# A change to a kernel

A Trainium2 kernel in Tile for eight cores. Each change is traced through the code before it is run; then its result is given, and at the end why.

## The inputs

From the reference program:

~~~python
D_MODEL = 1024
BATCH = 1
SEQ = 1024
DEPTH = 1
DN_HEAD_DIM = 128
DN_WIDTH = D_MODEL // 2
DN_HEADS = DN_WIDTH // DN_HEAD_DIM
SHORT_CONV = 4
GLA_VAL_DIM = 128
GLA_WIDTH = D_MODEL - DN_WIDTH
GLA_HEADS = GLA_WIDTH // GLA_VAL_DIM
GLA_KEY_DIM = GLA_VAL_DIM // 2
GLA_GATE_RANK = 16
GLA_TAU = 16.0
MIX_WIDTH = DN_WIDTH + GLA_WIDTH
IN_SPLITS = (DN_WIDTH, DN_WIDTH, DN_WIDTH, DN_WIDTH, DN_HEADS, DN_HEADS,
             GLA_HEADS * GLA_KEY_DIM, GLA_HEADS * GLA_KEY_DIM, GLA_WIDTH, GLA_WIDTH, GLA_GATE_RANK)
IN_WIDTH = sum(IN_SPLITS)
CHUNK = 64
D_FF = 2816
FFN_CONV = 3
ALPHA = (2.0 * DEPTH) ** 0.25
BETA_INIT = (8.0 * DEPTH) ** -0.25
EPS = 1e-6
kernel_name = "hybrid_deltanet_gla_convffn_deepnorm_adaln"
_first_inputs = setup_float32
_narrow_inputs = setup_float32
~~~

The reference program's inputs, by name, type and shape, before any split over the cores:

~~~text
x: bfloat16 [1, 1024, 1024]
c: bfloat16 [1, 1024]
ln0_g: bfloat16 [1024]
ln0_b: bfloat16 [1024]
w_ada: bfloat16 [1, 1024, 6144]
b_ada: bfloat16 [1, 6144]
w_in: bfloat16 [1, 1024, 3608]
dn_conv: bfloat16 [1, 4, 1536]
dn_a_log: bfloat16 [1, 4]
dn_dt_bias: bfloat16 [1, 4]
dn_norm_g: bfloat16 [1, 128]
gla_w_gate2: bfloat16 [1, 16, 256]
gla_b_gate: bfloat16 [1, 256]
gla_norm_g: bfloat16 [1, 128]
w_o: bfloat16 [1, 1024, 1024]
ln1_g: bfloat16 [1, 1024]
ln1_b: bfloat16 [1, 1024]
ffn_w_up: bfloat16 [1, 1024, 5632]
ffn_conv: bfloat16 [1, 3, 5632]
ffn_conv_b: bfloat16 [1, 5632]
ffn_w_down: bfloat16 [1, 2816, 1024]
ln2_g: bfloat16 [1, 1024]
ln2_b: bfloat16 [1, 1024]
~~~

## The kernel

This version passes the check below. Parts that the changes do not touch are left out, as marked.

~~~python
import numpy as np
import ml_dtypes
import concourse.bass as bass
from concourse import mybir
from concourse.libnrt import PhysicalAddress, get_dma_mask_from_physical, logical_to_physical_core_id
BF = mybir.dt.bfloat16
F32 = mybir.dt.float32
AF = mybir.ActivationFunctionType
ALU = mybir.AluOpType
AX = mybir.AxisListType
GROUPS = [list(range(8))]
ALPHA = 2.0 ** 0.25
EPS = 1e-6
NFF = 22
def input_shard_spec():
    r8 = ("core_a", "core_b", "hbm")
    hd = ("core_b", "hbm")
    return {
        "c": (None, r8),
        "w_ada": (None, r8, None),
        "dn_a_log": (None, hd),
        "gla_w_gate2": (None, None, hd),
        "gla_b_gate": (None, hd),
    }
LIMIT = 206 * 1024
LIFE = {
    "cf": (0, 1), "sumB": (4, 4), "xxx": (0, 0), "st": (0, 0), "mv": (0, 0), "hst": (0, 0), "lnv": (0, 0), "rs": (0, 0), "th": (0, 0), "sumA": (0, 0), "t8": (0, 0), "hTh": (0, 1), "rhs2": (0, 2), "brow": (0, 1), "yd": (0, 1), "spd": (0, 1), "junk2": (4, 4), "tb": (4, 5), "sso": (4, 4), "ft": (4, 4), "ftl": (4, 4), "st2": (7, 7), "y2": (7, 7),  "id0": (0, 9), "dum": (0, 0), "acs": (0, 0), "cb": (0, 7), "wupA": (0, 6), "wupB": (1, 6), "wdn": (5, 7), "wo": (4, 5),
    "r0T": (0, 5), "zg": (3, 4), "g2b": (0, 9), "b2b": (0, 9), "gtb": (0, 9),
    "wada": (0, 3), "xs": (0, 0), "xh": (0, 0), "xn": (0, 0), "xnh": (0, 0), "xr": (0, 4), "hT": (0, 3),
    "v1": (0, 0), "v2": (0, 0), "v3": (0, 4), "wqkv": (0, 1), "wgqk": (0, 3), "wzvg": (0, 3), "wgt": (0, 0),
    "ng": (0, 3), "diag": (0, 3), "gT": (0, 1), "ya": (0, 0), "sp": (0, 1), "laU": (0, 1), "dec": (0, 1),
    "dinc": (0, 3), "dstr": (0, 2), "E1": (0, 1), "E2": (0, 3), "E3": (0, 3), "E4": (0, 3), "pre": (0, 3),
    "KT": (1, 3), "QT": (1, 3), "K": (1, 3), "Q": (1, 3), "V": (1, 3), "vg": (0, 4), "sz": (0, 1),
    "qdm": (0, 3), "qd": (0, 4), "qg": (0, 4), "kdm": (0, 3), "gkT": (0, 3), "gkd": (0, 3), "gat": (0, 4),
    "Sx": (1, 4), "gS": (1, 3), "gSb": (1, 4), "sq": (1, 2), "sqT": (1, 2), "szv": (0, 3), "ez": (3, 3), "orow": (3, 4), "dfT": (3, 4), "gSin": (2, 4), "rxg": (2, 4), "kd": (1, 3), "vk": (1, 3), "deG": (1, 3),
    "N": (2, 2), "att": (2, 4), "SP": (3, 4), "rx": (3, 4), "Sin": (2, 4), "junk": (4, 4), "oz": (4, 4),
    "send": (4, 4), "recv": (2, 5), "oT": (4, 5), "dgt": (0, 0),
    "vv": (5, 5), "ony": (5, 5), "mean": (5, 5), "msq": (5, 5), "var": (5, 5), "rstd": (5, 5), "xc": (5, 5), "xt": (5, 6),
    "h1": (5, 6), "x1T": (5, 7), "act": (6, 7), "x1": (7, 7), "y2": (7, 7), "fin": (7, 8), "allo": (6, 8),
    "X4": (2, 3), "u": (3, 4), "nw": (3, 3), "AT": (3, 3), "QeT": (3, 4), "QPT": (3, 4),
}
def _consts():
    i = np.arange(128)
    r, c = i[:, None], i[None, :]
    up = (r <= c).astype(np.float32)
    gt = (r > c).astype(np.float32)
    one = np.ones((128, 128), np.float32)
    mid = np.broadcast_to((r <= 63), (128, 128)).astype(np.float32)
    f32 = np.concatenate(
        [up, gt, one, -(up - mid) / 16.0, -up / 16.0, -gt / 16.0], axis=1
    ).astype(np.float32)
    ident = np.eye(128, dtype=np.float32)
    def bd(k):
        return ((r // k) == (c // k)).astype(np.float32)
    masks = [ident, up, (r < c).astype(np.float32), bd(8)]
    for k in (8, 16, 32, 64):
        masks.append(-(bd(2 * k) - bd(k)) * up)
    b16 = np.concatenate(masks, axis=1).astype(ml_dtypes.bfloat16)
    fl = np.zeros((8, 128, 2), np.float32)
    for p in range(8):
        fl[p, :, 0] = 1.0 if p >= 4 else 0.0
        fl[p, :, 1] = 1.0 if p > 0 else 0.0
    return f32, b16, fl
def _route(arm, src, dst):
    base = arm.logical - arm.logical % 8
    a, b = (logical_to_physical_core_id(base + r, arm.pa.node_id) for r in (src, dst))
    p = PhysicalAddress.from_phys(b)
    return p.pnc, arm.pa.rid, get_dma_mask_from_physical(a, b)
def kernel(tc, ins, outs):
    nc = tc.nc
# ... lines 71 to 74 left out
    fl_d = nc.inline_tensor(flnp, name="cflag")
    pid = nc.partition_id()
    s = pid // 4
    h = pid % 4
    x = ins["x"][0]
    w_in = ins["w_in"][0].rearrange("(k p) n -> p k n", p=128)
    with tc.sbuf_pool(name="pers", bufs=1) as P, tc.psum_pool(name="ps", bufs=4) as PP:
        placed = []
        def ps(dt=F32, tag="mm"):
            return PP.tile([128, 2048 // (4 if dt == F32 else 2)], dt, name=tag, tag=tag)
        def pf(dt=F32):
            return ps(dt, "fl")
        def sb(name, shape, dt=BF, life=None):
            b, d = life or LIFE.get(name, (0, 9))
            n = 1
            for v_ in shape[1:]:
                n *= v_
            n = -(-n * (4 if dt == F32 else 2) // 64) * 64
            off = 0
            for o_, sz_, b_, d_ in sorted(placed):
                if b <= d_ and b_ <= d and off + n > o_ and o_ + sz_ > off:
                    off = o_ + sz_
            assert off + n <= LIMIT, (name, off, n, sorted(placed))
            placed.append((off, n, b, d))
            return P.tile(shape, dt, name=name, offset=off)
# ... lines 100 to 103 left out
        U, LG, ONE = cf[:, 0:128], cf[:, 128:256], cf[:, 256:384]
        UMU = cf[:, 384:640]
# ... lines 106 to 109 left out
        epst = sb("epst", [128, 1], F32)
        wupA = sb("wupA", [128, 4, 5632])
        wupB = sb("wupB", [128, 4, 5632])
        wdn = sb("wdn", [128, NFF, 1024])
        wo = sb("wo", [128, 8, 1024])
        r0T = sb("r0T", [128, 8, 160])
        zg = sb("zg", [128, 4, 2, 128])
# ... lines 117 to 121 left out
        def after(inst, others):
            inst = getattr(inst, "ins", inst)
            for o_ in others:
                tc.add_manual_dep(inst, getattr(o_, "ins", o_).name, mybir.DependencyInfo(mybir.DependencyClass.NoSync, mybir.DependencyReason.DATA), reason="table order")
        def table(name, others):
            after(nc.scalar.preload_act_table_set(name), others)
        exps, silus = [], []
        table("natural_log_exp_and_others", [])
        wada = sb("wadaA", [128, 2048], life=(0, 0))
        wadaB = sb("wada", [128, 4096])
        ccol = sb("ccol", [128, 1])
        xs = sb("xs", [128, 4, 1024])
        xh = sb("xh", [5, 1024])
        v1 = sb("v1", [64, 128])
        v1b = sb("v1b", [108, 128], life=(0, 0))
        v2 = sb("v2", [88, 128])
        v3 = sb("v3", [44, 128])
        wqkv = sb("wqkv", [128, 3, 8, 128])
        wgqk = sb("wgqk", [128, 8, 128])
        wzvg = sb("wzvg", [128, 8, 384])
        wgt = sb("wgt", [128, 8, 24])
# ... lines 143 to 146 left out
        ng = sb("ng", [128, 2, 128])
        q1, q2 = nc.sync, nc.scalar
        def rows(name):
            return ins[name].rearrange("o (j p) -> (o j) p", p=128) if len(ins[name].shape) == 2 else ins[name].rearrange("(j p) -> j p", p=128)
        nc.gpsimd.memset(halfm[:], -0.5)
# ... lines 152 to 166 left out
        q1.dma_start(out=xh[0:3, :], in_=x[509:512, :])
        q1.dma_start(out=xh[3:5, :], in_=x[bass.ds((pid * 128 + 1022) % 1024, 2), :])
        for c in range(2):
            q1.dma_start(out=xs[:, c, :], in_=x[bass.ds(s * 512 + c * 128, 128), :])
        q1.dma_start(out=wada[:, 0:2048], in_=ins["w_ada"][0][:, 0:2048])
# ... lines 172 to 176 left out
        q2.dma_start(out=ident, in_=id_d[:, :])
        def warm(n, src=None):
            pt = pf()
            for _ in range(n):
                nc.tensor.matmul(pt[:], dum[:, 0:128], dum[:] if src is None else src, start=True, stop=True)
# ... lines 182 to 186 left out
        with tc.manual_schedule(engines={mybir.EngineType.PE, mybir.EngineType.DVE, mybir.EngineType.Activation}):
# ... lines 188 to 193 left out
            xn = sb("xn", [128, 4, 1024])
            xnh = sb("xnh", [5, 1024])
# ... lines 196 to 200 left out
            lnv = sb("lnv", [128, 4], F32)
            def act_stats(src, n, mean, ssq, sm):
                nc.scalar.activation(acs[0:n, :], src, AF.Identity, accum_out=sm)
                nc.scalar.activation(mean, sm, AF.Copy, scale=-1.0 / 1024)
                nc.scalar.activation(acs[0:n, :], src, AF.Square, bias=mean, accum_out=ssq)
# ... lines 206 to 208 left out
            nc.gpsimd.tensor_scalar(xnh[:], xh[:], hst[:, 0:1], hst[:, 4:5], op0=ALU.add, op1=ALU.mult)
            def ada(j0, j1, name, gate, gate2=None):
                n = j1 - j0
                pt = ps()
                for j in range(j0, j1):
                    nc.tensor.matmul(pt[:, j - j0:j - j0 + 1], (wada if j < 16 else wadaB)[:, (j % 16 if j < 16 else j - 16) * 128:(j % 16 if j < 16 else j - 16) * 128 + 128], cond[:], start=True, stop=True)
                mine = sb("mine" + name, [128, n], F32, life=(0, 5))
                every = sb("every" + name, [128, 8, n], F32, life=(0, 5))
                nc.vector.tensor_copy(mine[:], pt[:, 0:n])
                if gate2 is not None:
                    nc.vector.tensor_copy(gate2, mine[:, 0:1])
                with tc.collective(replica_groups=GROUPS, shared_outs=[every[:]], sems=1) as cc:
                    cc.remote_dma_broadcast_einops(every[:], mine[:], remote_sem=cc.sems[0], repeat="R p f -> S p R f")
                    if gate is not None:
                        nc.gpsimd.tensor_copy(gate, mine[:, 0:1])
                    cc.wait_inc(cc.sems[0], 16, acquire=[every[:]])
                return every
            for c in range(2):
# ... lines 227 to 260 left out
            for c in range(2):
                nc.vector.tensor_scalar(xn[:, c, :], xs[:, c, :], mv[:, c, 0:1], rs[:, c:c + 1], op0=ALU.subtract, op1=ALU.mult)
            act_stats(xs[:, 3, :], 128, mv[:, 3, 0:1], mv[:, 3, 1:2], lnv[:, 3:4])
            nc.scalar.activation(lnv[:, 2:3], mv[:, 2, 1:2], AF.Ln, bias=epst[:])
            nc.scalar.activation(rs[:, 2:3], lnv[:, 2:3], AF.Exp, scale=-0.5)
            nc.vector.tensor_scalar(xn[:, 2, :], xs[:, 2, :], mv[:, 2, 0:1], rs[:, 2:3], op0=ALU.subtract, op1=ALU.mult)
            nc.scalar.activation(lnv[:, 3:4], mv[:, 3, 1:2], AF.Ln, scale=1.0 / 1024, bias=epst[:])
            nc.scalar.activation(rs[:, 3:4], lnv[:, 3:4], AF.Exp, scale=-0.5)
            ptk = [ps(BF) for _ in range(4)]
            pwm = pf()
            def trn(c):
                for k in range(8):
                    nc.tensor.transpose(ptk[k // 2][:, (k % 2) * 512 + c * 128:(k % 2) * 512 + (c + 1) * 128], xn[:, c, k * 128:(k + 1) * 128], ident)
            trn(0)
            trn(1)
            for _ in range(2):
                nc.tensor.matmul(pwm[:], dum[:, 0:128], xn[:, 1, 0:512], start=True, stop=True)
            trn(2)
            nc.vector.tensor_scalar(xn[:, 3, :], xs[:, 3, :], mv[:, 3, 0:1], rs[:, 3:4], op0=ALU.add, op1=ALU.mult)
            trn(3)
            pcv2 = pf(BF)
            nc.tensor.transpose(pcv2[:, 0:108], v1b[:], ident[0:108, 0:108])
            nc.tensor.transpose(pcv2[:, 128:216], v2[:], ident[0:88, 0:88])
            pth = pf(BF)
            pth3 = pth[:, 0:64].rearrange("p (k f) -> p k f", f=8)
            for k in range(8):
                nc.tensor.transpose(pth3[:, k, 0:5], xnh[:, k * 128:(k + 1) * 128], ident[0:5, 0:5])
            sumA = sb("sumA", [128, 16], F32)
            nc.vector.tensor_reduce(sumA[:], evA[:].rearrange("p r j -> p j r"), axis=AX.X, op=ALU.add)
# ... lines 290 to 299 left out
            nc.vector.tensor_copy(cv1[:, 64:124], pcv2[:, 0:60])
            hT = sb("hT", [128, 8, 512])
            hTh = sb("hTh", [128, 8, 4])
            def bc8(ap, n):
                return ap.unsqueeze(2).to_broadcast((128, 8, n))
            for k in range(8):
                if k in (0, 3, 6):
                    nc.scalar.activation(hT[:, k, :], ptk[k // 2][:, (k % 2) * 512:(k % 2) * 512 + 512], AF.Identity, bias=B1[:, k:k + 1], scale=S1[:, k:k + 1])
                else:
                    nc.vector.tensor_scalar(hT[:, k, :], ptk[k // 2][:, (k % 2) * 512:(k % 2) * 512 + 512], S1[:, k:k + 1], B1[:, k:k + 1], op0=ALU.mult, op1=ALU.add)
            xhT = sb("xhT", [128, 8, 5], F32)
            nc.vector.tensor_copy(xhT[:], pth3[:, :, 0:5])
            th = sb("th", [128, 8, 3], F32)
            nc.vector.tensor_tensor(th[:], xhT[:, :, 0:3], bc8(S1[:], 3), op=ALU.mult)
            nc.vector.tensor_tensor(hTh[:, :, 0:3], th[:], bc8(B1[:], 3), op=ALU.add)
        def f4(t):
            return t.rearrange("p c f -> p (c f)")
        def bc4(m, n=128):
            return m.unsqueeze(1).to_broadcast((m.shape[0], 4, n))
        gT = sb("gT", [25, 512], F32)
        rhs2 = sb("rhs2", [25, 72], F32)
        nc.gpsimd.memset(gT[:], 1.0)
        brow = sb("brow", [1, 72], F32)
        nc.gpsimd.memset(rhs2[:], 0.0)
        nc.gpsimd.memset(brow[:], 0.0)
        nc.gpsimd.tensor_scalar(rhs2[0:16, 0:64], wg2[:], -1.0, None, op0=ALU.mult)
        nc.gpsimd.tensor_copy(rhs2[0:24, 64:68], ident[0:24, 16:20])
        nc.gpsimd.tensor_scalar(rhs2[0:24, 68:72], ident[0:24, 20:24], -1.0, None, op0=ALU.mult)
        nc.gpsimd.tensor_scalar(brow[:, 0:64], gb[:], -1.0, None, op0=ALU.mult)
        nc.gpsimd.tensor_copy(brow[:, 64:68], dtb[:])
        nc.gpsimd.dma_start(out=rhs2[24:25, :], in_=brow[:])
        diag = sb("diag", [128, 12, 128])
        for i in (1, 0, 2):
            for j in range(4):
                nc.gpsimd.tensor_scalar(diag[:, 3 * j + i, :], ident, cv2[:, 88 + 3 * j + i:89 + 3 * j + i], None, op0=ALU.mult)
        xr = sb("xr", [128, 1024])
        nc.gpsimd.tensor_copy(xr[:], xn[:, bass.ds(h, 1), :].rearrange("p o f -> p (o f)"))
        pre = sb("pre", [128, 3, 516])
        def proj(i):
            pt = pf()
            for k in range(8):
                nc.tensor.matmul(pt[:], wqkv[:, i, k, :], hT[:, k, :], start=k == 0, stop=k == 7)
            if i:
                nc.vector.tensor_copy(pre[:, i, 4:516], pt[:])
            else:
                nc.scalar.copy(pre[:, i, 4:516], pt[:])
        vg = sb("vg", [128, 4, 128])
        sz = sb("szv", [128, 4, 256])
        def zvg(c):
            pt = pf()
            for k in range(8):
                nc.tensor.matmul(pt[:, 0:384], hT[:, k, c * 128:(c + 1) * 128], wzvg[:, k, :], start=k == 0, stop=k == 7)
            nc.vector.tensor_copy(vg[:, c, :], pt[:, 256:384])
            silus.append(nc.scalar.activation(sz[:, c, :], pt[:, 0:256], AF.Silu))
        KT = sb("KT", [128, 512])
        QT = sb("QT", [128, 512])
        K = sb("K", [128, 4, 128])
        Q = sb("Q", [128, 4, 128])
        V = sb("V", [128, 4, 128])
        def convT(i, dT):
            pt = pf()
            for j in range(4):
                nc.tensor.matmul(pt[:], diag[:, 3 * j + i, :], pre[:, i, 1 + j:513 + j], start=j == 0, stop=j == 3)
            silus.append(nc.scalar.activation(dT[:], pt[:], AF.Silu))
        def convR(i, dR):
            pt = pf()
            for c in range(4):
                for j in range(4):
                    nc.tensor.matmul(pt[:, c * 128:(c + 1) * 128], pre[:, i, 1 + j + 128 * c:129 + j + 128 * c], diag[:, 3 * j + i, :], start=j == 0, stop=j == 3)
            silus.append(nc.scalar.activation(f4(dR[:]), pt[:], AF.Silu))
        def rowsT(src, dR, E):
            pt = pf(BF)
            for c in range(4):
                nc.tensor.transpose(pt[:, c * 128:(c + 1) * 128], src[:, c * 128:(c + 1) * 128], ident)
            E(f4(dR[:]), pt[:, 0:512])
        ssn = sb("ssn", [128, 2, 4], F32)
        rn = sb("rn", [128, 2, 4], F32)
        ri = sb("ri", [128, 4], F32)
        cs = sb("cs", [128, 4], F32)
        onb = sb("onb", [128, 1])
        nc.gpsimd.memset(onb[:], 1.0)
        sqT = sb("sqT", [128, 2, 512])
        with tc.manual_schedule(engines={mybir.EngineType.PE}):
            pg = ps()
            for k in range(8):
                nc.tensor.matmul(pg[0:24, :], wgt[:, k, :], hT[:, k, :], start=k == 0, stop=k == 7)
            nc.scalar.copy(gT[0:24, :], pg[0:24, :])
            proj(1)
            pyd = ps()
            pyd4 = pyd[:, 0:32].rearrange("p (c f) -> p c f", f=8)
            for c in range(4):
                nc.tensor.matmul(pyd4[:, c, :], gT[:, c * 128:(c + 1) * 128], rhs2[:, 64:72], start=True, stop=True)
            yd = sb("yd", [128, 32], F32)
            spd = sb("spd", [128, 4, 8], F32)
            nea = sb("nea", [128, 1], F32)
            exps.append(nc.scalar.activation(nea[:], alog[:], AF.Exp))
            nc.scalar.activation(yd[:], pyd[:, 0:32], AF.Abs)
            nc.scalar.activation(yd[:], yd[:], AF.Exp, scale=-1.0)
            nc.scalar.activation(yd[:], yd[:], AF.Ln, bias=1.0)
            nc.vector.scalar_tensor_tensor(f4(spd[:]), pyd[:, 0:32], 0.0, yd[:], op0=ALU.max, op1=ALU.add)
# ... lines 400 to 402 left out
            nc.vector.tensor_scalar(la[:], spd[:, :, bass.ds(h, 1)].rearrange("p c o -> p (c o)"), nea[:], -1.0, op0=ALU.mult, op1=ALU.mult)
            laU = sb("laU", [128, 4, 128], F32)
            for c in range(0, 4, 2):
                nc.vector.tensor_tensor(laU[:, c:c + 2], U.unsqueeze(1).to_broadcast((128, 2, 128)), la[:, c:c + 2].unsqueeze(2).to_broadcast((128, 2, 128)), op=ALU.mult)
            nc.vector.tensor_copy(lb[:], spd[:, :, bass.ds(h + 4, 1)].rearrange("p c o -> p (c o)"))
            phh = pf()
            for i in range(3):
                for k in range(8):
                    nc.tensor.matmul(phh[:, i * 8:i * 8 + 3], wqkv[:, i, k, :], hTh[:, k, 0:3], start=k == 0, stop=k == 7)
            nc.vector.tensor_scalar(pre[:, :, 1:4], phh[:, 0:24].rearrange("p (i f) -> p i f", f=8)[:, :, 0:3], flag[:, 0:1], None, op0=ALU.mult)
            py = pf()
            py4 = py[:, 0:256].rearrange("p (c f) -> p c f", f=64)
            for c in range(4):
                nc.tensor.matmul(py4[:, c, :], gT[:, c * 128:(c + 1) * 128], rhs2[:, 0:64], start=True, stop=True)
            ya = sb("ya", [128, 256], F32, life=(0, 1))
            sp = sb("sp", [128, 4, 64], F32, life=(0, 1))
            nc.scalar.activation(ya[:], py[:, 0:256], AF.Abs)
            nc.scalar.activation(ya[:], ya[:], AF.Exp, scale=-1.0)
            nc.scalar.activation(ya[:], ya[:], AF.Ln, bias=1.0)
            nc.vector.scalar_tensor_tensor(f4(sp[:]), py[:, 0:256], 0.0, ya[:], op0=ALU.max, op1=ALU.add)
            proj(0)
            eG = sb("eG", [128, 12], F32)
            pd = ps()
            for c in range(4):
                nc.tensor.matmul(pd[:, c * 128:(c + 1) * 128], LG, laU[:, c, :], start=True, stop=True)
            pe = ps()
            nc.tensor.matmul(pe[:, 0:4], U, la[:], start=True, stop=True)
            nc.tensor.matmul(pe[:, 4:8], LG, la[:], start=True, stop=True)
            nc.tensor.matmul(pe[:, 8:12], ONE, la[:], start=True, stop=True)
            dec = sb("dec", [128, 4, 128])
            dinc = sb("dinc", [128, 4, 128])
            dstr = sb("dstr", [128, 4, 128])
            exps.append(nc.scalar.activation(f4(dec[:]), pd[:], AF.Exp))
            exps.append(nc.scalar.activation(beta[:], lb[:], AF.Exp, scale=-1.0))
            exps.append(nc.scalar.activation(eG[:], pe[:, 0:12], AF.Exp))
            nc.vector.tensor_tensor(dstr[:], dec[:], bc4(m_str), op=ALU.mult)
            E13 = sb("E1", [64, 4, 2, 128], F32, life=(0, 3))
            E2 = sb("E2", [64, 4, 128], F32)
            E4 = sb("E4", [128, 4, 64], F32)
# ... lines 442 to 467 left out
            N = sb("N", [128, 4, 128])
            att = sb("att", [128, 4, 128])
# ... lines 470 to 475 left out
        nc.vector.tensor_scalar(ssn[:, 1, :], pss[:, 4:8], EPS, None, op0=ALU.add)
        def nt(name):
            return sb(name, [128, 4, 128], life=LIFE.get(name, (2, 2)))
        ib = bc4(ident)
        ib2 = ident.unsqueeze(1).to_broadcast((128, 2, 128))
        T = {n: nt(n) for n in ("Nd", "NdT", "INdT", "N2", "A2", "N2T", "A4", "WT", "X0", "XT0", "Z0", "X1", "XT1", "X4")}
# ... lines 482 to 485 left out
        kd = sb("kd", [128, 4, 128])
        vk = sb("vk", [128, 4, 256])
        deG = sb("deG", [128, 4, 128])
# ... lines 489 to 492 left out
        rk, rq = rn[:, 0, :], rn[:, 1, :]
# ... lines 494 to 498 left out
        nc.gpsimd.tensor_tensor(ri[:], ssn[:, 0, :], rk, op=ALU.mult)
        def mm(g, lhs, rhs, eye=False):
            pt = ps()
            for i in range(2):
                c = 2 * g + i
                o_ = pt[:, i * 128:(i + 1) * 128]
                if eye:
                    nc.tensor.matmul(o_, ident, ident, start=True, stop=False)
                nc.tensor.matmul(o_, lhs[:, c, :], rhs[:, c, :], start=not eye, stop=True)
            return pt[:, 0:256].rearrange("p (c f) -> p c f", f=128)
        def inv(g):
            sl = slice(2 * g, 2 * g + 2)
            A, D = nc.scalar.copy, nc.vector.tensor_copy
            E, F = (A, D) if g == 0 else (D, A)
# ... lines 513 to 526 left out
            yield
            p4 = mm(g, T["N2T"], T["N2"], True)
            pw = mm(g, T["A2"], T["INdT"])
            E(T["A4"][:, sl], p4)
            F(T["WT"][:, sl], pw)
            yield
# ... lines 533 to 537 left out
            for i in range(4):
# ... lines 539 to 546 left out
                yield
        qdm = sb("qdm", [64, 4, 128])
        qd = sb("qd", [64, 4, 128])
        qg = sb("qg", [64, 4, 128])
        kdm = sb("kdm", [64, 4, 128])
        gkT = sb("gkT", [64, 512])
        gkd = sb("gkd", [128, 4, 64])
        gat = sb("gat", [128, 4, 128])
        nc.gpsimd.memset(gat[:], 0.0)
        Sx = sb("Sx", [128, 256])
        nc.gpsimd.memset(Sx[:], 0.0)
        gS = sb("gS", [64, 4, 128], F32)
        gSb = sb("gSb", [64, 4, 128])
        def filler():
            pq = pf()
            for k in range(8):
                nc.tensor.matmul(pq[:], wgqk[:, k, :], hT[:, k, :], start=k == 0, stop=k == 7)
                if k % 2:
                    yield
            nc.vector.scalar_tensor_tensor(qdm[:], pq[0:64, :].rearrange("p (c f) -> p c f", f=128), 0.125, E1, op0=ALU.mult, op1=ALU.mult)
            nc.vector.scalar_tensor_tensor(qd[:], pq[0:64, :].rearrange("p (c f) -> p c f", f=128), 0.125, E3, op0=ALU.mult, op1=ALU.mult)
            nc.scalar.copy(gkT[:], pq[64:128, :])
            nc.vector.tensor_tensor(f4(kdm[:]), gkT[:], f4(E2[:]), op=ALU.mult)
            pt = pf(BF)
            for cc_ in range(4):
                nc.tensor.transpose(pt[:, cc_ * 64:(cc_ + 1) * 64], gkT[:, cc_ * 128:(cc_ + 1) * 128], ident[0:64, 0:64])
            nc.vector.tensor_tensor(f4(gkd[:]), pt[:, 0:256], f4(E4[:]), op=ALU.mult)
            yield
        def run(gens):
            while gens:
                for g in list(gens):
                    try:
                        next(g)
                    except StopIteration:
                        gens.remove(g)
        run([inv(0), inv(1)])
        rowsT(KT, K, nc.scalar.copy)
        proj(2)
        convR(2, V)
        evB = ada(16, 48, "B", wupA[:, 0, 0:1])
        wup_d = ins["ffn_w_up"][0].rearrange("(k p) n -> p k n", p=128)
        wdn_d = ins["ffn_w_down"][0].rearrange("(k p) n -> p k n", p=128)
        for k in range(4):
            q1.dma_start(out=wupA[:, k, :], in_=wup_d[:, k, :])
        nc.gpsimd.tensor_tensor(br[:], beta[:], rk, op=ALU.mult)
        nc.gpsimd.tensor_tensor(rkl[:], rk, eG[:, 4:8], op=ALU.mult)
        nc.gpsimd.tensor_scalar(nbr[:], br[:], -1.0, None, op0=ALU.mult)
        nc.gpsimd.tensor_scalar(rqs[:], rq, 128.0 ** -0.5, None, op0=ALU.mult)
        for c in range(4):
            nc.gpsimd.tensor_scalar(vk[:, c, 128:256], K[:, c, :], eG[:, c:c + 1], None, op0=ALU.mult)
            nc.gpsimd.tensor_scalar(vk[:, c, 0:128], V[:, c, :], ri[:, c:c + 1], None, op0=ALU.mult)
            nc.gpsimd.tensor_scalar(kd[:, c, :], K[:, c, :], rkl[:, c:c + 1], None, op0=ALU.mult)
        for k in range(4):
            q1.dma_start(out=wupB[:, k, :], in_=wup_d[:, 4 + k, :])
        X = T["X4"]
        u = nt("u")
        nw = nt("nw")
        AT = nt("AT")
        QeT = nt("QeT")
        pu = []
        for c in range(4):
            pt = ps()
            nc.tensor.matmul(pt[:, 0:256], X[:, c, :], vk[:, c, :], start=True, stop=True)
            nc.scalar.activation(nw[:, c, :], pt[:, 128:256], AF.Identity, scale=nbr[:, c:c + 1])
            nc.vector.tensor_scalar(u[:, c, :], pt[:, 0:128], br[:, c:c + 1], None, op0=ALU.mult)
            nc.gpsimd.tensor_scalar(deG[:, c, :], ident, eG[:, c:c + 1], None, op0=ALU.mult)
        for c in range(4):
            pt = ps()
            nc.tensor.matmul(pt[:, 0:128], nw[:, c, :], kd[:, c, :], start=True, stop=True)
            nc.vector.scalar_tensor_tensor(AT[:, c, :], ident, eG[:, 8 + c:9 + c], pt[:, 0:128], op0=ALU.mult, op1=ALU.add)
        SP = sb("SP", [128, 3, 256])
        for c in range(4):
            pt = ps()
            nc.tensor.matmul(pt[:, 0:128], kd[:, c, :], u[:, c, :], start=True, stop=c == 0)
            if c == 0:
                nc.tensor.matmul(pt[:, 128:256], AT[:, 0, :], ident, start=True, stop=True)
            elif c < 3:
                nc.tensor.matmul(pt[:, 0:128], AT[:, c, :], SP[:, c - 1, 0:128], start=False, stop=True)
                nc.tensor.matmul(pt[:, 128:256], AT[:, c, :], SP[:, c - 1, 128:256], start=True, stop=True)
            else:
                nc.tensor.matmul(pt[:, 0:128], AT[:, c, :], SP[:, c - 1, 0:128], start=False, stop=True)
            if c < 3:
                nc.vector.tensor_copy(SP[:, c, :], pt[:, 0:256])
            else:
                nc.vector.tensor_copy(Sx[:, 0:128], pt[:, 0:128])
        rowsT(QT, Q, nc.scalar.copy)
        run([filler()])
        for c in range(4):
            zvg(c)
        table("natural_log_exp_and_others", silus)
        for c in range(4):
            if c:
                nc.gpsimd.tensor_tensor(Pg[:, c:c + 1], Pg[:, c - 1:c], E3[:, c - 1, 127:128], op=ALU.mult)
            else:
                nc.gpsimd.memset(Pg[:, 0:1], 1.0)
        pga = pf()
        p4 = pga[:].rearrange("p (c f) -> p c f", f=128)
        for c in range(4):
            nc.tensor.matmul(p4[0:64, c, :], kdm[:, c, 0:64], qdm[:, c, :], start=True, stop=True)
            nc.tensor.matmul(p4[64:128, c, 64:128], kdm[:, c, 64:128], qdm[:, c, 64:128], start=True, stop=True)
        pgs = pf()
        for c in range(4):
            nc.tensor.matmul(pgs[0:64, c * 128:(c + 1) * 128], gkd[:, c, :], vg[:, c, :], start=True, stop=True)
        nc.scalar.copy(gS[:, 0, :], pgs[0:64, 0:128])
        nc.scalar.copy(gSb[:, 0, :], pgs[0:64, 0:128])
        for c in range(1, 4):
            nc.vector.scalar_tensor_tensor(gS[:, c, :], gS[:, c - 1, :], E3[:, c, 127:128], pgs[0:64, c * 128:(c + 1) * 128], op0=ALU.mult, op1=ALU.add)
            if c < 3:
                nc.scalar.copy(gSb[:, c, :], gS[:, c, :])
            else:
                nc.scalar.copy(Sx[0:64, 128:256], gS[:, c, :])
        pkq = pf()
        for c in range(4):
            cc_ = slice(c * 128, (c + 1) * 128)
            nc.tensor.matmul(pkq[:, cc_], KT[:, cc_], QT[:, cc_], start=True, stop=True)
        for c in range(4):
            nc.scalar.activation(att[:, c, :], pkq[:, c * 128:(c + 1) * 128], AF.Identity, scale=rk[:, c:c + 1])
        g0a, b0a = sb("g0a", [128, 8], F32), sb("b0a", [128, 8], F32)
        nc.vector.tensor_scalar(g0a[:], g0, ALPHA, None, op0=ALU.mult)
        nc.vector.tensor_scalar(b0a[:], b0, ALPHA, None, op0=ALU.mult)
        pt = pf(BF)
        for k in range(8):
            nc.tensor.transpose(pt[:, k * 128:(k + 1) * 128], xr[:, k * 128:(k + 1) * 128], ident)
        for k in range(8):
            nc.scalar.activation(r0T[:, k, 0:128], pt[:, k * 128:(k + 1) * 128], AF.Identity, scale=g0a[:, k:k + 1], bias=b0a[:, k:k + 1])
        tr = sb("tr", [128, 8, 2], F32)
        nc.vector.tensor_tensor(tr[:], xhT[:, :, 3:5], bc8(g0a[:], 2), op=ALU.mult)
        nc.vector.tensor_tensor(r0T[:, :, 128:130], tr[:], bc8(b0a[:], 2), op=ALU.add)
        Sin = sb("Sin", [128, 256])
        nc.gpsimd.memset(Sin[:], 0.0)
        with tc.collective(replica_groups=GROUPS, shared_outs=[Sin[:]], sems=1, alternate_barrier_sems=True) as cc:
            for arm in tc.SwitchCoreId([mybir.EngineType.Pool], n=512):
                me = arm.logical % 8
                if me < 4:
                    pnc, rid, mask = _route(arm, me, me + 4)
                    cc.remote_dma(Sin[:], Sx[:], remote_sem=cc.sems[0], pid=pnc, routing_id=rid, dma_engine_mask=mask)
                else:
                    cc.wait_entry_barrier(synchronizes=[Sin[:]])
                    cc.wait_inc(cc.sems[0], bin(_route(arm, me - 4, me)[2]).count("1"), acquire=[Sin[:]])
        nc.gpsimd.tensor_copy(wo[:, 0, 0:1], Sx[:, 0:1])
        q1.dma_start(out=wo[:], in_=ins["w_o"][0].rearrange("(k p) n -> p k n", p=128))
        nc.vector.tensor_tensor(att[:], att[:], dinc[:], op=ALU.mult)
        for c in range(4):
            pt = ps()
            nc.tensor.matmul(pt[:, 0:128], Q[:, c, :], deG[:, c, :], start=True, stop=False)
            nc.tensor.matmul(pt[:, 0:128], nw[:, c, :], att[:, c, :], start=False, stop=True)
            (nc.scalar.copy if c % 2 else nc.vector.tensor_copy)(QeT[:, c, :], pt[:, 0:128])
        nc.vector.tensor_tensor(gat[0:64], p4[0:64], m_inc[0:64].unsqueeze(1).to_broadcast((64, 4, 128)), op=ALU.mult)
        nc.vector.tensor_tensor(gat[64:128, :, 64:128], p4[64:128, :, 64:128], m_inc[64:128, 64:128].unsqueeze(1).to_broadcast((64, 4, 64)), op=ALU.mult)
        nc.gpsimd.tensor_tensor(zg[:].rearrange("p c a f -> p c (a f)"), sz[:], ng[:].rearrange("p a f -> p (a f)").unsqueeze(1).to_broadcast((128, 4, 256)), op=ALU.mult)
        QPT = nt("QPT")
        for c in range(1, 4):
            pt = pf()
            nc.tensor.matmul(pt[:, 0:128], SP[:, c - 1, 128:256], QeT[:, c, :], start=True, stop=True)
            nc.scalar.copy(QPT[:, c, :], pt[:, 0:128])
        for c in range(4):
            nc.scalar.activation(qg[:, c, :], qd[:, c, :], AF.Identity, scale=Pg[:, c:c + 1])
        sumB = sb("sumB", [128, 32], F32)
        nc.vector.tensor_reduce(sumB[:], evB[:].rearrange("p r j -> p j r"), axis=AX.X, op=ALU.add)
        nc.vector.tensor_tensor(modB[:], sumB[:], b_adaT[:, 16:48], op=ALU.add)
        gt1, gtf1 = sb("gt1", [128, 8], F32), sb("gtf1", [128, 8], F32)
        S2, B2 = sb("S2", [128, 8], F32), sb("B2", [128, 8], F32)
        tb = sb("tb", [128, 8], F32)
        nc.vector.tensor_scalar(gt1[:], modB[:, 0:8], 1.0, None, op0=ALU.add)
        nc.vector.tensor_scalar(gtf1[:], modB[:, 24:32], 1.0, None, op0=ALU.add)
        gtb = sb("gtb", [128, 1024], life=(4, 7))
        dgt = sb("dgt", [128, 8, 128], life=(4, 5))
        for k in range(8):
            nc.gpsimd.tensor_scalar(dgt[:, k, :], ident, gtf1[:, k:k + 1], None, op0=ALU.mult)
# ... lines 716 to 721 left out
        oz = sb("oz", [128, 4, 256])
        dfT = sb("dfT", [128, 2, 4, 128])
        po = [pf() for _ in range(4)]
        for c in range(4):
            d, g = po[c][:, 0:128], po[c][:, 128:256]
            nc.tensor.matmul(d, att[:, c, :], u[:, c, :], start=True, stop=False)
            if c > 0:
                nc.tensor.matmul(d, QeT[:, c, :], SP[:, c - 1, 0:128], start=False, stop=False)
            nc.tensor.matmul(g, gat[:, c, :], vg[:, c, :], start=False, stop=False)
            if c > 0:
                nc.tensor.matmul(g, qd[:, c, :], gSb[:, c - 1, :], start=False, stop=False)
        for c in range(4):
            d, g = po[c][:, 0:128], po[c][:, 128:256]
            nc.tensor.matmul(d, (QPT if c else QeT)[:, c, :], Sin[:, 0:128], start=False, stop=False)
            nc.tensor.matmul(g, qg[:, c, :], Sin[0:64, 128:256], start=False, stop=True)
            nc.vector.tensor_tensor(oz[:, c, :], po[c][:, 0:256], zg[:, c].rearrange("p a f -> p (a f)"), op=ALU.mult)
            nc.scalar.activation(junk[:, 0, :], d, AF.Square, scale=rqs[:, c:c + 1], accum_out=sso[:, c, 0:1])
            if c % 2:
                nc.scalar.activation(junk[:, 1, :], g, AF.Square, accum_out=sso[:, c, 1:2])
            else:
                nc.vector.bn_stats(bst[:, c // 2, :], g)
                nc.vector.bn_aggr(bmv[:, c // 2, :], bst[:, c // 2, :])
        nc.vector.tensor_tensor(bmv[:, :, 0], bmv[:, :, 0], bmv[:, :, 0], op=ALU.mult)
        nc.vector.tensor_tensor(bmv[:, :, 0], bmv[:, :, 0], bmv[:, :, 1], op=ALU.add)
        nc.vector.tensor_scalar(sso[:, 0:4:2, 1], bmv[:, :, 0], 128.0, None, op0=ALU.mult)
        nc.scalar.activation(f4(ftl[:]), f4(sso[:]), AF.Ln, scale=1.0 / 128, bias=epst[:])
        nc.scalar.activation(f4(ft[:]), f4(ftl[:]), AF.Exp, scale=-0.5)
        nc.vector.tensor_tensor(ft[:, :, 0], ft[:, :, 0], rqs[:], op=ALU.mult)
        for c in range(4):
            nc.vector.tensor_scalar(dfT[:, 0, c, :], ident, ft[:, c, 0:1], None, op0=ALU.mult)
        for c in range(4):
            if c < 3:
                nc.scalar.activation(dfT[:, 1, c, :], ident, AF.Identity, scale=ft[:, c, 1:2])
            else:
                nc.gpsimd.tensor_scalar(dfT[:, 1, c, :], ident, ft[:, c, 1:2], None, op0=ALU.mult)
        pt = ps()
        for _ in range(6):
# ... lines 759 to 763 left out
        for j in range(2):
            pt = ps()
            for c in range(4):
                nc.tensor.matmul(pt[:, c * 128:(c + 1) * 128], oz[:, c, j * 128:(j + 1) * 128], dfT[:, j, c, :], start=True, stop=True)
            src = pt[:].rearrange("p (c f) -> p c f", f=128)
            E = nc.vector.tensor_copy if j else nc.scalar.copy
            E(send[:, :, j, 0:128], src)
            E(send[:, 1:4, j, 128:130], src[:, 0:3, 126:128])
            E(hal[:, j, 0:2], src[:, 3, 126:128])
        with tc.collective(replica_groups=GROUPS, shared_outs=[recv[:]], sems=2, alternate_barrier_sems=True) as cc:
            for arm in tc.SwitchCoreId([mybir.EngineType.Pool], n=512):
                me = arm.logical % 8
# ... lines 776 to 785 left out
                src_ = [b_ + r for r in range(4)] + ([0, 1, 2, 3] if me == 4 else [])
                cc.wait_inc(cc.sems[0], 2 * sum(bin(_route(arm, r, me)[2]).count("1") for r in src_), acquire=[recv[:]])
                cc.wait_inc(cc.sems[1], loc, acquire_for_writing=[send[:], hal[:]], block_collective=True)
        nc.gpsimd.tensor_copy(wdn[:, 0, 0:1], recv[:, 0, 0, 0:1])
        for k in range(0, NFF, 2):
# ... lines 791 to 804 left out
        pt = pf()
# ... lines 806 to 860 left out
        ring = {}
        def wk(nm):
            if nm not in ring:
                ring[nm] = [[sb("%s%d" % (nm, i_), [128, 128], life=(6, 6)) for i_ in range(4)], 0]
            lst = ring[nm]
            lst[1] += 1
            return lst[0][lst[1] % 4]
        act = sb("act", [128, NFF, 128])
        allo = sb("allo", [128, 8, 1024])
        fsil = []
        def conv(o_, j, dst):
            t0 = wk("t0")
            t1 = wk("t1")
            nc.scalar.activation(t0[:], o_[:, 2:130], AF.Identity, scale=cv3[:, j:j + 1], bias=fcb[:, j:j + 1])
            nc.vector.scalar_tensor_tensor(t1[:], o_[:, 1:129], cv2[:, 44 + j:45 + j], t0[:], op0=ALU.mult, op1=ALU.add)
            nc.vector.scalar_tensor_tensor(dst, o_[:, 0:128], cv2[:, j:j + 1], t1[:], op0=ALU.mult, op1=ALU.add)
# ... lines 877 to 893 left out
        pt = ps(BF)
# ... lines 895 to 899 left out
        q1.dma_start(out=g2b[:], in_=ins["ln2_g"][:, :].to_broadcast((128, 1024)))
        q1.dma_start(out=b2b[:], in_=ins["ln2_b"][:, :].to_broadcast((128, 1024)))
# ... lines 902 to 934 left out
        with tc.collective(replica_groups=GROUPS, shared_outs=[allo[:]], sems=3) as cc:
            for arm in tc.SwitchCoreId([mybir.EngineType.Pool], n=512):
# ... lines 937 to 940 left out
                if me == 0:
                    n = sum(bin(_route(arm, r, 0)[2]).count("1") for r in range(8))
                    for i, (a, b) in enumerate(cuts):
                        cc.wait_inc(cc.sems[i], n, acquire=[allo[:, :, a:b]])
        o3 = outs[0][0].rearrange("(r p) f -> p r f", p=128)
        for i, (a, b) in enumerate(cuts):
            (nc.sync if i % 2 else nc.scalar).dma_start(out=o3[:, :, a:b], in_=allo[:, :, a:b])
~~~

## The check

Each version is built for the chip and then run in the instruction-level simulator with its race detector on. The run must end, and the outputs must be finite and agree with the reference within bounds. A version can fail by a data race, a semaphore race, a deadlock, NaN or inf, wrong values, a read of memory that it has not written, or a refusal by the build. The simulator fills memory that was never written with NaN and refuses most reads of bytes that still belong to an earlier tile. Tile gives a tile its slot at its first write; tiles of one tag take their slots in the order in which the code first writes them, while other ready work may be reordered; a deadlock over slots is found when the kernel is built. The race detector takes semaphore waits and drains, with what follows from them, as order. Queue order serves between TensorE's matmuls and transposes, except in the row-tile case below; on another engine it does not order a compute instruction's write after an earlier compute instruction's read, whatever the distance. It also counts as data races, when nothing orders them, two engines on one PSUM bank and 32-partition quadrant, reads included; two matmuls from different row tiles of one tiling mode into one bank and quadrant; and two Pool instructions in which different Q7 cores both read or both write the same 16 partitions, the cores being counted from each operand's start partition. A wait on an engine's compute instruction covers its earlier compute instructions. Most reads of SBUF or PSUM bytes last written under another tensor's name are refused, padding included.

## Change 1, to the kernel above

~~~diff
--- before.py
+++ after.py
@@ -345,11 +345,15 @@
                 nc.scalar.copy(pre[:, i, 4:516], pt[:])
         vg = sb("vg", [128, 4, 128])
         sz = sb("szv", [128, 4, 256])
-        def zvg(c):
+        def gv(c):
             pt = pf()
             for k in range(8):
-                nc.tensor.matmul(pt[:, 0:384], hT[:, k, c * 128:(c + 1) * 128], wzvg[:, k, :], start=k == 0, stop=k == 7)
-            nc.vector.tensor_copy(vg[:, c, :], pt[:, 256:384])
+                nc.tensor.matmul(pt[:, 0:128], hT[:, k, c * 128:(c + 1) * 128], wzvg[:, k, 256:384], start=k == 0, stop=k == 7)
+            nc.vector.tensor_copy(vg[:, c, :], pt[:, 0:128])
+        def zg_(c):
+            pt = pf()
+            for k in range(8):
+                nc.tensor.matmul(pt[:, 0:256], hT[:, k, c * 128:(c + 1) * 128], wzvg[:, k, 0:256], start=k == 0, stop=k == 7)
             silus.append(nc.scalar.activation(sz[:, c, :], pt[:, 0:256], AF.Silu))
         KT = sb("KT", [128, 512])
         QT = sb("QT", [128, 512])
@@ -583,10 +587,10 @@
         rowsT(KT, K, nc.scalar.copy)
         proj(2)
         convR(2, V)
-        evB = ada(16, 48, "B", wupA[:, 0, 0:1])
+        evB = ada(16, 48, "B", None)
         wup_d = ins["ffn_w_up"][0].rearrange("(k p) n -> p k n", p=128)
         wdn_d = ins["ffn_w_down"][0].rearrange("(k p) n -> p k n", p=128)
-        for k in range(4):
+        for k in range(1, 4):
             q1.dma_start(out=wupA[:, k, :], in_=wup_d[:, k, :])
         nc.gpsimd.tensor_tensor(br[:], beta[:], rk, op=ALU.mult)
         nc.gpsimd.tensor_tensor(rkl[:], rk, eG[:, 4:8], op=ALU.mult)
@@ -632,18 +636,12 @@
         rowsT(QT, Q, nc.scalar.copy)
         run([filler()])
         for c in range(4):
-            zvg(c)
-        table("natural_log_exp_and_others", silus)
+            gv(c)
         for c in range(4):
             if c:
                 nc.gpsimd.tensor_tensor(Pg[:, c:c + 1], Pg[:, c - 1:c], E3[:, c - 1, 127:128], op=ALU.mult)
             else:
                 nc.gpsimd.memset(Pg[:, 0:1], 1.0)
-        pga = pf()
-        p4 = pga[:].rearrange("p (c f) -> p c f", f=128)
-        for c in range(4):
-            nc.tensor.matmul(p4[0:64, c, :], kdm[:, c, 0:64], qdm[:, c, :], start=True, stop=True)
-            nc.tensor.matmul(p4[64:128, c, 64:128], kdm[:, c, 64:128], qdm[:, c, 64:128], start=True, stop=True)
         pgs = pf()
         for c in range(4):
             nc.tensor.matmul(pgs[0:64, c * 128:(c + 1) * 128], gkd[:, c, :], vg[:, c, :], start=True, stop=True)
@@ -655,12 +653,32 @@
                 nc.scalar.copy(gSb[:, c, :], gS[:, c, :])
             else:
                 nc.scalar.copy(Sx[0:64, 128:256], gS[:, c, :])
+        Sin = sb("Sin", [128, 256])
+        nc.gpsimd.memset(Sin[:], 0.0)
+        with tc.collective(replica_groups=GROUPS, shared_outs=[Sin[:]], sems=1, alternate_barrier_sems=True) as cc:
+            for arm in tc.SwitchCoreId([mybir.EngineType.Pool], n=512):
+                me = arm.logical % 8
+                if me < 4:
+                    pnc, rid, mask = _route(arm, me, me + 4)
+                    cc.remote_dma(Sin[:], Sx[:], remote_sem=cc.sems[0], pid=pnc, routing_id=rid, dma_engine_mask=mask)
+                else:
+                    cc.wait_entry_barrier(synchronizes=[Sin[:]])
+                    cc.wait_inc(cc.sems[0], bin(_route(arm, me - 4, me)[2]).count("1"), acquire=[Sin[:]])
+        nc.gpsimd.tensor_copy(wupA[:, 0, 0:1], Sx[:, 0:1])
+        nc.gpsimd.tensor_copy(wo[:, 0, 0:1], Sx[:, 0:1])
+        q1.dma_start(out=wupA[:, 0, :], in_=wup_d[:, 0, :])
+        q1.dma_start(out=wo[:], in_=ins["w_o"][0].rearrange("(k p) n -> p k n", p=128))
         pkq = pf()
         for c in range(4):
             cc_ = slice(c * 128, (c + 1) * 128)
             nc.tensor.matmul(pkq[:, cc_], KT[:, cc_], QT[:, cc_], start=True, stop=True)
         for c in range(4):
-            nc.scalar.activation(att[:, c, :], pkq[:, c * 128:(c + 1) * 128], AF.Identity, scale=rk[:, c:c + 1])
+            nc.vector.scalar_tensor_tensor(att[:, c, :], pkq[:, c * 128:(c + 1) * 128], rk[:, c:c + 1], dinc[:, c, :], op0=ALU.mult, op1=ALU.mult)
+        pga = pf()
+        p4 = pga[:].rearrange("p (c f) -> p c f", f=128)
+        for c in range(4):
+            nc.tensor.matmul(p4[0:64, c, :], kdm[:, c, 0:64], qdm[:, c, :], start=True, stop=True)
+            nc.tensor.matmul(p4[64:128, c, 64:128], kdm[:, c, 64:128], qdm[:, c, 64:128], start=True, stop=True)
         g0a, b0a = sb("g0a", [128, 8], F32), sb("b0a", [128, 8], F32)
         nc.vector.tensor_scalar(g0a[:], g0, ALPHA, None, op0=ALU.mult)
         nc.vector.tensor_scalar(b0a[:], b0, ALPHA, None, op0=ALU.mult)
@@ -672,20 +690,9 @@
         tr = sb("tr", [128, 8, 2], F32)
         nc.vector.tensor_tensor(tr[:], xhT[:, :, 3:5], bc8(g0a[:], 2), op=ALU.mult)
         nc.vector.tensor_tensor(r0T[:, :, 128:130], tr[:], bc8(b0a[:], 2), op=ALU.add)
-        Sin = sb("Sin", [128, 256])
-        nc.gpsimd.memset(Sin[:], 0.0)
-        with tc.collective(replica_groups=GROUPS, shared_outs=[Sin[:]], sems=1, alternate_barrier_sems=True) as cc:
-            for arm in tc.SwitchCoreId([mybir.EngineType.Pool], n=512):
-                me = arm.logical % 8
-                if me < 4:
-                    pnc, rid, mask = _route(arm, me, me + 4)
-                    cc.remote_dma(Sin[:], Sx[:], remote_sem=cc.sems[0], pid=pnc, routing_id=rid, dma_engine_mask=mask)
-                else:
-                    cc.wait_entry_barrier(synchronizes=[Sin[:]])
-                    cc.wait_inc(cc.sems[0], bin(_route(arm, me - 4, me)[2]).count("1"), acquire=[Sin[:]])
-        nc.gpsimd.tensor_copy(wo[:, 0, 0:1], Sx[:, 0:1])
-        q1.dma_start(out=wo[:], in_=ins["w_o"][0].rearrange("(k p) n -> p k n", p=128))
-        nc.vector.tensor_tensor(att[:], att[:], dinc[:], op=ALU.mult)
+        for c in range(4):
+            zg_(c)
+        table("natural_log_exp_and_others", silus)
         for c in range(4):
             pt = ps()
             nc.tensor.matmul(pt[:, 0:128], Q[:, c, :], deG[:, c, :], start=True, stop=False)
~~~

### Trace

1. Hunks in order.
 - `zvg` becomes `gv` (PSUM columns 0:128, weights `wzvg[:, k, 256:384]`, writes `vg`) and `zg_` (columns 0:256, Silu into `sz`). Tag "fl".
 - `ada(16, 48, "B", None)`: the Pool copy into `wupA[:, 0, 0:1]` goes; the first weight loop covers k = 1..3.
 - `gv` runs where `zvg` ran; `table(...)` and the `pga` matmuls leave that place.
 - `Sin`, its memset and collective, and the `wo` gate and load move up to just after the `Sx` write. A `wupA` gate and the k = 0 load join them.
 - `att` becomes a VectorE `scalar_tensor_tensor` with `rk` and `dinc`; `pga` follows; `att *= dinc` goes.
 - `zg_` and `table` now follow `r0T`.

2. Split projection. Old: `pt[:, 0:384]` with `vg` from 256:384 and `sz` from 0:256. New: weight columns 256:384 land in 0:128 and `vg` is copied from 0:128; columns 0:256 feed Silu. Each group has eight matmuls, start at k = 0, stop at k = 7, one per bank. Trips c = 0, 2, 3 give the same values. `vg` precedes `pgs`, which reads it. `sz` has one reader before `oz`, the `zg` product on Pool, still later in the code. Values hold.

3. `att`. Operands: `pkq` in PSUM, `rk[:, c:c + 1]` as a [128, 1] pointer, `dinc[:, c, :]` in SBUF, bf16 output in SBUF. The Trainium skill's PSUM page allows VectorE one tensor input from PSUM, and there is one. All start at partition 0. The write of `dinc` is in left-out lines; the old code read the same tile slightly later, with no printed write between the two places. The old pair computed pkq·rk, rounded to bf16, then times dinc; the new one rounds once. `rk` has already been used for `br`. Closed.

4. `wupA`. Life is (0, 6), so `sb` gives it bytes shared with no tile living in 0..6. Do the ungated loads for k = 1..3 touch another tile's bytes? No: nothing live in those phases overlaps. Slice k = 0 gets one column from `Sx[:, 0:1]`, then a DMA over all of `wupA[:, 0, :]`: a write after a write on one tile, which the framework orders. k = 0, 1, 2, 3 are all loaded. Dropping the gate inside `ada` leaves `cc.wait_inc(cc.sems[0], 16, ...)` and the broadcast unchanged.

5. `Sx` and `Sin`. `Sx` is zeroed by Pool, columns 0:128 come from the c = 3 step of the SP loop, and `Sx[0:64, 128:256]` from the c = 3 step of `gS`. All three precede the collective in code, so the framework tracks `remote_dma` behind them. `Sin` is zeroed first; receivers keep `wait_entry_barrier` and `wait_inc` with the same mask counts. The sequence of collectives remains A, B, `Sin`, `recv`, final, so the alternation of barrier semaphores is unchanged.

6. Lives around `Sin` (2, 4). It may lie on bytes of tiles ending at phase 1. The code it moved past reads `KT`, `QT`, `rk`, `dinc`, `xr`, `xhT`: none ends at 1. In allocation, `Sin` (512 B) now precedes `g0a`, `b0a` (64 B each) and `tr` (64 B). Growth is zero, only the order differs; the total cannot be formed because allocations are left out.

7. Tag "fl", 4 slots. New order: gv0..gv3, pgs, pkq, pga, pt (r0T), z0, z1, z2, z3, then QPT. z0 likely takes the slot of pgs, z1 of pkq, z2 of pga, z3 of pt. Does z2 wait for something behind it? The readers of `pga` are the two `gat` products, written after `zg_`. They need `p4`, `m_inc` and the memset `gat`, nothing from z2 or later. This code lies outside the `manual_schedule` blocks, so ready VectorE work may go ahead of the blocked z2. The wait ends once `gat` is formed: no cycle. The QeT matmuls use tag "mm".

8. `wo` against `sz`. `wo` has life (4, 5) and `szv` (0, 3), so `sb` may overlap them, and `wo` is now written before `sz` in the code. Estimating offsets from the printed allocations: `wdn` gives 45056 B before `wo`. If `zg` sits under `cf`, the stack there is wada 8192, v3 256, wqkv 6144, wgqk 2048, wzvg 6144, ng 512, hT 8192, hTh 64, gT 2048, rhs2 320, brow 320, diag 3072, xr 2048, pre 3136, vg 1024, which is 43520. `szv` then runs to 45568, 512 B into `wo`. Left-out allocations could shift this, but an overlap is plausible.

9. Consequence of that overlap. If `wo` took the bytes first, `sz` would wait for its release, which needs the output projection, which needs `oz`, `zg` and `sz`: a cycle. Can `wo` be first? By the same estimate `KT`, `QT`, `K`, `Q`, `V` follow `szv` into the `wo` range. They are already written, and `Q` is read by `nc.tensor.matmul(pt[:, 0:128], Q[:, c, :], deG[:, c, :], ...)`, after `zg_` in code. The gate therefore cannot get its bytes until the c = 3 trip of QeT. z0 and its Silu stand earlier and need only `hT`, `wzvg` and the slot of `pgs`, whose readers are the `gS` chain. The gate also stands behind the collective on Pool. So `sz` should take its bytes first, and `wo` then waits for the `zg` product, which does not depend on `wo`.

10. Limit of step 9. The r0T activations stand before the Silu on ScalarE, so the QeT matmuls could in principle end first. The collective ahead of the gate makes that less likely, but no printed line forbids it. This stays a possible deadlock, not a certain one.

11. Other tiles with lengthened use: `hT`, `wzvg` (0, 3) are read by `zg_`, and `kdm`, `qdm` by `pga`. Tiles of life 4 or later over them are first written after `zg_`. If `wo` covers any of them, it waits for their readers, none of which needs `wo`.

12. Activation tables. `silus` collects convT, convR and the four `zg_` calls before `table("natural_log_exp_and_others", silus)`. Identity and copy are filler in every set by the Trainium skill's ScalarE page. The Ln into `ftl` stands after the preload. Closed.

13. PSUM sharing. `pga` keeps its matmul regions; `gat` reads 0:64 in full and 64:128 only in columns 64:128, exactly what was written. z2 enters that bank only after release, so no two engines meet there unordered.

14. Weighing. Values, operands, collectives and semaphores hold. The riskiest new access is the early `wo` gate against the later first write of `sz`; the line that closes it is the QeT matmul reading `Q`, which holds the range until after `zg_` can start. The residual fault is a slot deadlock at build. The forecast is a pass, with that reserve.

Verdict before the run: it passes the check (chance of passing: 66 in 100).

### Result

The version deadlocked.

~~~text
concourse.bass_interp.DeadlockException: Deadlock detected!
Tile szv_397 (needed by I-1859, InstActivation from kernel.py::357) is waiting for a slot of tag 'offset=139264 bytes=2048 bufs=1 align_bytes=32' of pool 'pers' (bufs=1); live tiles on the bytes of that tag's free slots: wo_117.
Tile fl_1911 (needed by I-1912, InstMatmult from kernel.py::707) is waiting for a slot of tag 'fl' (without tag= or offset=, a tile's tag is its name) of pool 'ps' (bufs=4); all of that tag's slots are held by fl_1850, fl_1860, fl_1870, fl_1880.
Tile g2b_8481 (needed by I-8483, InstDMACopy from kernel.py::907) is waiting for a slot of tag 'offset=5632 bytes=2048 bufs=1 align_bytes=32' of pool 'pers' (bufs=1); live tiles on the bytes of that tag's free slots: wupA_114.
Tile b2b_8482 (needed by I-8484, InstDMACopy from kernel.py::908) is waiting for a slot of tag 'offset=7680 bytes=2048 bufs=1 align_bytes=32' of pool 'pers' (bufs=1); live tiles on the bytes of that tag's free slots: wupA_114.
If the tiles on a line above must be live at the same time, raise bufs= for their tag or give some of them another tag.
If tiles on the same bytes must be live at the same time, give one of them other bytes, for example with offset= or a larger ring window.
Core 0, ins I-1890, InstLoadActFuncSet from kernel.py::127 deadlocked waiting for instruction I-1879, InstActivation from kernel.py::357 to start in instruction I-1890
Core 0, ins I-1890, InstLoadActFuncSet from kernel.py::127 deadlocked waiting for instruction I-1859, InstActivation from kernel.py::357 to start in instruction I-1890
Core 0, ins I-1909, InstTensorTensor from kernel.py::703 deadlocked waiting for instruction I-1879, InstActivation from kernel.py::357 to complete in instruction I-1909
Core 0, ins I-1909, InstTensorTensor from kernel.py::703 deadlocked waiting for instruction I-1859, InstActivation from kernel.py::357 to complete in instruction I-1909
[cut]
~~~

## Trying a fix

Step 9 found the cycle, then wrongly dismissed it. I-1859 needs `szv_397`, whose bytes `wo_117` holds; overlapping first writes keep program order, and change 1 puts the `wo` gate before `zg_`. A repair can write `wo` after `sz`, keeping the early collective. The message is cut.

~~~diff
--- before.py
+++ after.py
@@ -666,7 +666,5 @@
                     cc.wait_inc(cc.sems[0], bin(_route(arm, me - 4, me)[2]).count("1"), acquire=[Sin[:]])
         nc.gpsimd.tensor_copy(wupA[:, 0, 0:1], Sx[:, 0:1])
-        nc.gpsimd.tensor_copy(wo[:, 0, 0:1], Sx[:, 0:1])
         q1.dma_start(out=wupA[:, 0, :], in_=wup_d[:, 0, :])
-        q1.dma_start(out=wo[:], in_=ins["w_o"][0].rearrange("(k p) n -> p k n", p=128))
         pkq = pf()
         for c in range(4):
@@ -694,4 +692,6 @@
             zg_(c)
         table("natural_log_exp_and_others", silus)
+        nc.gpsimd.tensor_copy(wo[:, 0, 0:1], Sx[:, 0:1])
+        q1.dma_start(out=wo[:], in_=ins["w_o"][0].rearrange("(k p) n -> p k n", p=128))
         for c in range(4):
             pt = ps()
~~~

With `sz` first written before `wo`, the gate waits for the `zg` product and the QeT readers of `Q`, none of which needs `wo`. That is the order of the passing kernel. No allocation moves, so offsets and space stay the same. The four `zg_` tiles already obtained their "fl" slots in the failing run. The remaining risk is a race or wrong value from the early collective or the ungated `wupA` loads, which the deadlock could have hidden. Chance of passing: 86 in 100.

The patched version passed the check.

The run confirms that `sz` ahead of the `wo` gate removes the deadlock and that no race or wrong value lay behind it; the patched version was not run on a chip. The patch cures the fault, giving up only the earlier `wo` gate and load. That the gate waits for "the QeT readers of `Q`" rests on left-out allocations. Extending the declared life of `szv` to phase 4 is another place.

## Why change 1 failed

Tile keeps the first writes of overlapping placed tiles in program order: a later one waits for the last use of those written earlier on its bytes. The declared lives `"wo": (4, 5)` and `"szv": (0, 3)` let `sb` share bytes without fixing an order. Before the change `zvg` wrote `sz` ahead of the `wo` gate in the code, so `wo` waited for the `zg` product, which needs nothing of `wo`. Change 1 puts the gate first, so the Silu waits for the last use of `wo`, in the output projection among the left-out lines, and that needs `sz` through `zg` and `oz`.

On a chip. The build stops while the instructions are being ordered, so no program exists and nothing reaches a chip.

The trace in hindsight. Steps 8 and 9 found the overlap and the cycle, and step 9 then dropped it: "So `sz` should take its bytes first". Step 14 closed it with "the QeT matmul reading `Q`, which holds the range until after `zg_` can start". That line can only delay `wo`; it does not put `sz` ahead of it, because Tile keeps the order in which the code first writes the overlapping tiles. Step 10 left it at "a possible deadlock, not a certain one", but with the overlap given and the gate first in the code, it is certain. The collective that steps 9 and 10 leaned on gives no other order: by default `cc.wait_inc` only declares a count and holds no engine, and the gate touches `Sx` and `wo`, not the acquired `Sin`.

Step 7 judged the "fl" slots without asking whether the Silu that frees each one could get `szv`. The patched version leaves that sequence of "fl" tiles alone and passes.

The sum of 43520 in step 8 was right: 5632 + 2·45056 + 43520 is the reported 139264, if `wupA` starts at 5632.

To carry over. When a change moves a tile's first write past the first write of another tile whose declared life lets it share the bytes, expect Tile to keep the new program order, whatever is ready first. If the release of the tile now written first needs the other tile, restore the old order of the two first writes or lengthen the declared life.
